# A change to a kernel

A Trainium2 kernel in raw Bass. Each change is traced through the code before it is run; then its result is given, and at the end why.

## The inputs

From the reference program:

~~~python
D_MODEL = 1024
BATCH = 1
SEQ = 128
DEPTH = 2
DEC_BATCH = 1
DEC_SEQ = 512
PAST_LEN = 128
GRID_W = 64
N_HEADS = 8
HEAD_DIM = 64
W_ATT = N_HEADS * HEAD_DIM
NA_ROWS = 8
NA_COLS = 16
NA_SPAN = 2 * NA_COLS
ROPE_BASE = 10000.0
Q_BLOCK = 128
W_CONV = 512
CONV_K = 31
W_POOL = 512
POOL_WINDOWS = (2, 4, 8, 16)
POOL_GROUP = W_POOL // len(POOL_WINDOWS)
W_SGU = 512
SGU_GROUPS = 4
SGU_GROUP_W = W_SGU // SGU_GROUPS
SGU_CHUNK = 128
N_BRANCH = 4
BRANCH_W = 512
N_EXPERTS = 16
EC_CAPACITY = 2
D_EXPERT = 1024
EPS = 1e-6
NEG_INF = -1e30
IN_SIZES = (W_ATT, W_ATT, W_ATT, 2 * W_CONV, W_POOL, W_SGU, W_SGU, N_BRANCH * D_MODEL)
D_IN = sum(IN_SIZES)
IN_SPLITS = tuple(int(s) for s in np.cumsum(IN_SIZES)[:-1])
kernel_name = "hybrid_diffusion_parallel_mixer_step"
_drawn_inputs = setup_inputs
def setup_inputs(seed: int = 0) -> dict:
    key = jax.random.key(seed)
    ks = iter(jax.random.split(key, 40))
    nrm = lambda shape, s: jax.random.normal(next(ks), shape, jnp.float32) * s
    D = D_MODEL
    return {
        'x_prompt': nrm((BATCH, SEQ, D), 1.0),
        'x_sample': nrm((DEC_BATCH, DEC_SEQ, D), 1.0),
        'cache_k': nrm((DEC_BATCH, DEPTH, N_HEADS, PAST_LEN, HEAD_DIM), 1.0),
        'cache_v': nrm((DEC_BATCH, DEPTH, N_HEADS, PAST_LEN, HEAD_DIM), 1.0),
        'c': nrm((DEC_BATCH, D), 1.0),
        'c_ctx': nrm((D,), 1.0),
        'w_ada': nrm((DEPTH, D, 6 * D), 0.5 * D ** -0.5),
        'b_ada': nrm((DEPTH, 6 * D), 0.02),
        'norm1_g': 1.0 + nrm((DEPTH, D), 0.02),
        'w_in': nrm((DEPTH, D, D_IN), D ** -0.5),
        'rpb': nrm((DEPTH, N_HEADS, 2 * NA_ROWS - 1, 2 * NA_COLS - 1), 0.1),
        'conv_w': nrm((DEPTH, CONV_K, W_CONV), CONV_K ** -0.5),
        'conv_b': nrm((DEPTH, W_CONV), 0.02),
        'conv_ln_g': 1.0 + nrm((DEPTH, W_CONV), 0.02),
        'conv_ln_b': nrm((DEPTH, W_CONV), 0.02),
        'pool_w': nrm((DEPTH, len(POOL_WINDOWS), POOL_GROUP, POOL_GROUP), POOL_GROUP ** -0.5),
        'pool_scale': 1.0 + nrm((DEPTH, W_POOL), 0.02),
        'sgu_ln_g': 1.0 + nrm((DEPTH, W_SGU), 0.02),
        'sgu_ln_b': nrm((DEPTH, W_SGU), 0.02),
        'sgu_w': nrm((DEPTH, SGU_GROUPS, SGU_CHUNK, SGU_CHUNK), SGU_CHUNK ** -0.5),
        'sgu_b': 1.0 + nrm((DEPTH, SGU_GROUPS, SGU_CHUNK), 0.02),
        'w_branch': nrm((DEPTH, N_BRANCH, BRANCH_W, D), BRANCH_W ** -0.5),
        'w_out': nrm((DEPTH, D, D), D ** -0.5),
        'norm2_g': 1.0 + nrm((DEPTH, D), 0.02),
        'w_router': nrm((DEPTH, D, N_EXPERTS), D ** -0.5),
        'w1': nrm((DEPTH, N_EXPERTS, D, D_EXPERT), D ** -0.5),
        'w3': nrm((DEPTH, N_EXPERTS, D, D_EXPERT), D ** -0.5),
        'w2': nrm((DEPTH, N_EXPERTS, D_EXPERT, D), D_EXPERT ** -0.5),
        'final_g': 1.0 + nrm((D,), 0.02),
    }
def setup_inputs(seed=0):
    import zlib
    import numpy as np
    out = dict(_drawn_inputs(seed))
    spreads = {}
    factors = {'cache_k': 3.915,
     'cache_v': 3.288,
     'norm1_g': 2.902,
     'rpb': 8.0,
     'conv_b': 7.116,
     'conv_ln_g': 8.0,
     'conv_ln_b': 21.395,
     'pool_scale': 8.0,
     'sgu_ln_g': 8.0,
     'sgu_ln_b': 8.0,
     'sgu_b': 8.0,
     'norm2_g': 6.863,
     'final_g': 7.448}
    for name, (base, spread) in spreads.items():
        noise = np.random.default_rng([zlib.crc32(name.encode()), seed]).standard_normal(out[name].shape)
        drawn = base * np.exp(spread * noise) if base else spread * noise
        out[name] = __import__('jax').numpy.asarray(drawn.astype(out[name].dtype))
    for name, factor in factors.items():
        out[name] = (out[name] * factor).astype(out[name].dtype)
    return out
~~~

## The kernel

This version passes the check below. Parts that the changes do not touch are left out, as marked.

~~~python
from contextlib import ExitStack
import numpy as np
import concourse.bass as bass
from concourse import mybir
F32 = mybir.dt.float32
U32 = mybir.dt.uint32
ALU = mybir.AluOpType
ACT = mybir.ActivationFunctionType
AX = mybir.AxisListType.X
P = 128
LAYERS = 2
D = 1024
KC = D // P
LAT, CTX = 512, 128
TOK = LAT + CTX
HALF = TOK // 2
TT = TOK // P
HEADS, HD = 8, 64
PAIRS = HEADS // 2
GRID_W, ROWS, COLS = 64, LAT // 64, 16
BW = 512
BC = BW // P
# ... lines 23 to 29 left out
NE = 16
CAPL, CAPC = 2 * LAT // NE, 2 * CTX // NE
CAP = CAPL + CAPC
HALVES = 2 * NE
EPS = 1e-6
NEG = -1e30
SLOTS = 3
# ... lines 37 to 53 left out
TILE_AT = [{_t: _n for _n, _t in enumerate(_tiles)} for _tiles in TILES]
# ... lines 55 to 64 left out
EXP_BLOCKS = 6
FIRST_BLOCKS, LOOP_BLOCKS, LAST_BLOCKS = 4, 3 * (HALVES - 2), 2
STAGES = 4
MIX_AT, EXP_AT, _at = [], [], 0
for _l in range(LAYERS):
    MIX_AT.append(_at)
    _at += len(MIX_ORDER[_l]) + (len(NEXT_ADA) if _l == 0 else 0)
    EXP_AT.append(_at)
    _at += EXP_BLOCKS * NE
BLOCK_AT = [{_b: MIX_AT[_l] + _n for _n, _b in enumerate(MIX_ORDER[_l])} for _l in range(LAYERS)]
for _n, _b in enumerate(NEXT_ADA):
    BLOCK_AT[1][_b] = EXP_AT[0] - len(NEXT_ADA) + _n
def tile_count(phase, m):
    return sum(name != "ada" for name, _ in TILES[0][:TILE_AT[0][phase, m] + 1])
def staged_before(l, n):
# ... lines 80 to 85 stand in the diff
SQ_AT, ADD_AT, NORM_AT = {}, {}, {}
_sq = _add = _norm = 0
# ... lines 88 to 94 stand in the diff
PER_LAYER = dict(
    x_stored=16, x_back=16, params_in=16, cache_in=32, ffn_zeroed=32, pads_zero=1,
    tile_done=33, conv_sig=8, conv_in=8, pool_in=8, u_ready=4, zv_ready=5, q_in=8, k_in=8, v_in=8,
    conv_summed=1, conv_mean=1, conv_centred=8, conv_var=1, conv_norm=6, conv_ready=4,
    pool_d=4, poolw_done=4, pool_ready=8, sgu_norm=5, sgu_mixed=4, sgu_ready=4, turned=8, roped=8,
    v_turned=5, v_tok=5, prob_pad=1, bias_built=24,
    s_done=20, s_ready=40, p_exp=40, p_norm=40, p_turned=40, pt_ready=40, o_done=20, o_ready=8,
    gate_done=32, gate_sig=64, br_done=32, br_used=32, out_done=8, x_mixed=16,
# ... lines 103 to 109 stand in the diff
        out[name] = at
        at += n
    return out, at
PAR, NPAR = _layout([("b_ada", 48), ("g1", KC), ("g2", KC), ("conv_b", BC), ("conv_g", BC),
                     ("conv_beta", BC), ("pool_scale", BC), ("conv_w", BC * TAPS), ("router", KC * NE),
                     ("pool_w", BW), ("sgu_w", BW), ("sgu_g", BW), ("sgu_beta", BW), ("sgu_b", BW)])
CON, NCON = _layout([("cos", LAT), ("sin", LAT), ("ident", P), ("ones", P), ("perm", P),
# ... lines 117 to 121 left out
def step_kernel(nc, a):
    with ExitStack() as ctx:
        def sb(name, n):
            return ctx.enter_context(nc.sbuf_tensor(name, [P, n], F32))
        def sem(name):
            return ctx.enter_context(nc.semaphore(name))
        ring = sb("ring", SLOTS * 4096)
# ... lines 129 to 131 left out
        region_b = sb("region_b", 3 * BC * TOK + BC * 656)
        region_r = sb("region_r", 7168)
# ... lines 134 to 136 left out
        sig = sb("sig", 2 * TOK)
        rstd = sb("rstd", 656)
# ... lines 139 to 142 left out
        PS = [ctx.enter_context(nc.psum_tensor(f"ps{i}", [P, 2, 512], F32)) for i in range(4)]
# ... lines 144 to 149 left out
        ones, ident, perm = con("ones", P), con("ident", P), con("perm", P)
        cosT, sinT = con("cos", LAT), con("sin", LAT)
        mod3 = mod[:, :].rearrange("p (c g) -> p c g", g=2)
        msc = mscale[:, :].rearrange("p (n k g) -> p n k g", n=2, g=2)
        sq2 = sq[:, :].rearrange("p (b t) -> p b t", b=2)
# ... lines 155 to 183 left out
        gv = region_x[:, 2560:5120].rearrange("p (t c) -> p t c", t=TT)
        mixed = region_x[:, 1920:2560]
        nmax, rsum, rinv = small[:, 0:2], small[:, 2:4], small[:, 4:6]
        stats6 = small[:, 8:38].rearrange("p (t s) -> p t s", t=TT)
        stats2 = small[:, 38:48].rearrange("p (t s) -> p t s", t=TT)
        vroot = small[:, 48:53]
        merged = region_x[:, :].rearrange("p (k t) -> p k t", k=KC)
        h_tok = region_x[:, :].rearrange("p (t d) -> p t d", t=TT)
        ffn_tok = h_tok
        xs_half = [region_b[0:CAP, b * 512:(b + 1) * 512] for b in range(2)]
        xs_first, xs_rows = region_b[0:CAP, 0:D], region_r[0:CAP, 640:640 + D]
        y_tok = region_b[0:CAP, D:2 * D]
        affT = region_r[0:NE, 1664:2304]
        stage = [region_b[:, 2048:6144], region_b[:, 6144:10240], hT[:, 0:4096], region_x[:, 0:4096]]
        xs = region_r[:, 0:KC * CAP].rearrange("p (k c) -> p k c", k=KC)
        HC = 4 * CAP
        sil = [region_r[:, 3200 + b * HC:3200 + (b + 1) * HC] for b in range(2)]
        xs_next = region_r[:, 3840:3840 + KC * CAP]
        act = region_r[:, 4608:4608 + KC * CAP].rearrange("p (f c) -> p f c", f=KC)
        yT = region_r[:, 5632:5632 + HC].rearrange("p (k c) -> p k c", k=4)
        logit_row = region_r[:, 2560:3200].rearrange("p (b t) -> p b t", b=2)
        affW = region_r[0:NE, 640:1280]
        best = region_r[0:NE, 1280:1280 + CAP]
        best_at = region_r[0:NE, 1408:1408 + CAP]
        aff = rstd[:, 0:80].rearrange("p (t e) -> p t e", t=TT)
        best_raw = region_r[0:NE, 1536:1536 + CAP].bitcast(U32)
# ... lines 210 to 221 stand in the diff
            squared square_used norm_sum var_ready root_ready xr_ready h_ready hc_ready ada_rows ada_row_in ada_turned ada_part_in ada_half mod_sum mod_ready
            tile_done conv_sig conv_in pool_in u_ready zv_ready q_in k_in v_in
            pads_zero conv_summed conv_mean conv_centred conv_var conv_norm conv_ready
            pool_d poolw_done pool_ready sgu_norm sgu_mixed sgu_ready turned roped
            v_turned v_tok prob_pad bias_built
            s_done s_ready p_exp p_norm p_turned pt_ready o_done o_ready
            gate_done gate_sig br_done br_used out_done x_mixed
# ... lines 229 to 235 stand in the diff
            n = {}
            def inc(ins, name=own, by=1):
                n[name] = n.get(name, 0) + by
                ins.then_inc(S[name], by)
                return n[name]
            def link(ins, name=own):
                eng.wait_ge(S[name], inc(ins, name))
            return link, inc
        def needs(eng, l):
            def need(name, n):
                eng.wait_ge(S[name], l * PER_LAYER[name] + n)
            return need
        @block.sync
        def _(sp):
            def load(n, src):
                s = n % SLOTS
                sp.wait_ge(slot_used[s], first_in_slot(n) + 1)
                sp.dma_start(ring[:, s * 4096:(s + 1) * 4096], src).then_inc(slot_loaded[s], 16)
            sp.dma_start(region_m[:, :], a["x0"]).then_inc(start_in, 16)
# ... lines 255 to 263 stand in the diff
                        return a["w_first"][l, n]
                    n -= FIRST_BLOCKS
                    return a["w_exp"][l, n // 3, n % 3] if n < LOOP_BLOCKS else a["w_last"][l, n - LOOP_BLOCKS]
                def load_stage(n):
                    if n >= SLOTS + STAGES:
                        before = EXP_AT[l] + n - STAGES
                        sp.wait_ge(slot_loaded[before % SLOTS], 16 * (first_in_slot(before) + 1))
                    at = (n - SLOTS) % STAGES
                    sp.dma_start(stage[at], expert_block(n)).then_inc(stage_in[at], 16)
# ... lines 273 to 275 left out
                load_stage(SLOTS)
                load_stage(SLOTS + 1)
                if l == 0:
                    for n, b in enumerate(NEXT_ADA):
                        load(BLOCK_AT[1][b], a["w_ada"][n])
                for n in range(SLOTS):
                    load(EXP_AT[l] + n, expert_block(n))
                need("h2_turned", TT)
                load_stage(SLOTS + 2)
# ... lines 285 to 290 stand in the diff
            sp.wait_ge(stored, 16 * KC)
            sp.wait_ge(kv_stored, 2 * 16 * LAYERS)
        @block.tensor
        def _(pe):
# ... lines 295 to 300 left out
            def weights(n, turns=0):
                s = n % SLOTS
                pe.wait_ge(slot_loaded[s], 16 * (first_in_slot(n) + 1 + turns))
                return ring[:, s * 4096:(s + 1) * 4096].rearrange("p (k n) -> p k n", k=KC)
            def read(n):
                pending.append(n % SLOTS)
            def columns(split):
                return ((0, 0, HALF), (1, HALF, TOK)) if split == "half" else ((0, 0, LAT), (1, LAT, TOK))
            def over_partitions(ps, total, ranges, done):
                for b, t0, t1 in ranges:
# ... lines 311 to 318 stand in the diff
            def layer(l):
                need = needs(pe, l)
                block_at = BLOCK_AT[l]
                tile = [0]
                def evacuated(name, m):
# ... lines 324 to 326 left out
                    signal, each = {"pool": ("pool_in", 2), "u": ("u_ready", 1), "v": ("zv_ready", 1), "q": ("q_in", 2),
                                    "k": ("k_in", 2), "val": ("v_in", 2)}[name]
                    return signal, each * (m + 1)
# ... lines 330 to 339 left out
                def project(w, m, split):
# ... lines 341 to 403 left out
                pe.wait_ge(S["square_used"], ADD_AT["conv", l] + BC - 1)
# ... lines 405 to 458 left out
                def scores(u):
# ... lines 460 to 467 left out
                    rows = [slice(hb * HD, (hb + 1) * HD) for hb in range(2)]
# ... lines 469 to 489 left out
                def weigh_values(u):
# ... lines 491 to 497 left out
                    for i, (_, n, src) in enumerate(chunks):
                        for hb in range(2):
                            rows, cols = slice(hb * HD, (hb + 1) * HD), slice((2 * m + hb) * HD, (2 * m + hb + 1) * HD)
# ... lines 501 to 521 left out
                for o, n in enumerate(GATE_ORDER):
                    base = block_at["gate", 2 * n]
                    split = "group" if n == 1 else "half"
# ... lines 525 to 611 left out
                last.then_inc(S["logit_turned"], 1)
# ... lines 613 to 626 left out
                pe.transpose(PS[3][0:CAP, 0, NE:2 * NE], best_at, ident[0:NE, 0:NE]).then_inc(S["best_turned"], 1)
# ... lines 628 to 634 left out
                def turn_rows(g, b=0):
                    if type(g) is int and g < 2:
                        pe.wait_ge(rows_in[0], l * (8 * NE) + 16)
# ... lines 638 to 643 left out
                def turn_y(j):
# ... lines 645 to 649 left out
                    last.then_inc(S["y_turned"], 1)
                def expert_block(n, turns, ps, moving, done):
                    w = weights(EXP_AT[l] + n, turns)
                    for m in range(4):
                        for k in range(KC):
                            for at in range(0, P, WCOLS):
                                z = (m, k, at) == (3, KC - 1, P - WCOLS)
                                ins = (pe.matmul if z else mm)(
                                    ps[at:at + WCOLS, m * CAP:(m + 1) * CAP],
# ... lines 659 to 661 left out
                    read(EXP_AT[l] + n)
                def expert_half(i, n, turns, second):
# ... lines 664 to 667 left out
                    if type(i) is not int or i:
                        need("xs_parked", i)
                    turn_rows(i + 2)
                    if type(i) is not int or i:
                        need("b_used", i)
                    expert_block(n + 1, turns, b_ps, xs, "b_done")
                    if second:
                        turn_y(i - 3)
                        need("act_ready", i - 1)
                        expert_block(n + 2, turns, y_ps, act, "y_done")
                turn_rows(0, 0)
                turn_rows(1, 1)
                expert_half(0, 0, 0, False)
# ... lines 681 to 701 stand in the diff
            for l in range(LAYERS):
                layer(l)
        @block.scalar
        def _(sc):
            sc.dma_start(cond[:, :], a["cond"]).then_inc(cond_in, 16)
            sc.dma_start(consts[:, :], a["consts"]).then_inc(start_in, 16)
            sc.wait_ge(cond_in, 16)
# ... lines 709 to 717 stand in the diff
                sc.activation(ap, ap, ACT.Sqrt).then_inc(S["root_ready"], 1)
            def modulate(l, norm):
                at = KC * NORM_AT["mix" if norm else "in", l]
                sc.wait_ge(S["mod_ready"], 2 * l + norm + 1)
                for k in range(KC):
                    sc.wait_ge(S["xr_ready"], at + k + 1)
                    sc.activation(h[:, k, 0:LAT], h[:, k, 0:LAT], ACT.Identity, scale=msc[:, norm, k, 0:1],
                                  bias=mod3[:, 24 * norm + k, 0:1]).then_inc(S["h_ready"], 1)
# ... lines 726 to 734 left out
            def layer(l):
# ... lines 736 to 768 left out
                for c in range(BC):
# ... lines 770 to 772 left out
                    for b, t0, t1 in ((0, 0, LAT), (1, LAT, TOK)):
                        sc.activation(sig2[:, c % 2, t0:t1], ps[:, b, 0:t1 - t0], ACT.Sigmoid).then_inc(S["conv_sig"], 1)
# ... lines 775 to 803 left out
                sc.activation(rstd[:, 0:CLEN], rstd[:, 0:CLEN], ACT.Sqrt).then_inc(S["root_ready"], 1)
                def pool_out(g):
                    need("poolw_done", g + 1)
                    for b, t0, t1 in ((0, 0, LAT), (1, LAT, TOK)):
                        sc.activation(br_pool[:, g, t0:t1], PS[3][:, b, 0:t1 - t0], ACT.Copy,
                                      scale=par("pool_scale", BC)[:, g:g + 1]).then_inc(S["pool_ready"], 1)
                def by_group(phase, m, dst, ctx_dst, scale, name):
                    ps = tile_of(phase, m)
                    sc.activation(group_major(dst), in_rows(ps[:, 0, :]), ACT.Copy, scale=scale).then_inc(S[name], 1)
# ... lines 813 to 815 left out
                for m in range(PAIRS):
                    by_group("q", m, qs[:, m, 0:LAT], qs[:, m, LAT:TOK], HD ** -0.5, "q_in")
                    if m == 1:
                        root(3 * l + 2, vroot)
                        for c in range(BC):
                            need("conv_norm", 2 + c + 1)
                            sc.activation(br_conv[:, c, 0:CLEN], br_conv[:, c, 0:CLEN], ACT.Silu,
                                          scale=par("conv_g", BC)[:, c:c + 1],
                                          bias=par("conv_beta", BC)[:, c:c + 1]).then_inc(S["conv_ready"], 1)
# ... lines 825 to 837 left out
                def copy_turned(u, hb):
# ... lines 839 to 842 left out
                    if hb == 0:
                        sc.activation(sig[:, TOK:TOK + n * P], PS[2][:, 1, 0:n * P], ACT.Copy).then_inc(S["pt_ready"], 1)
# ... lines 845 to 891 left out
                sc.activation(logit_row, PS[3][:, :, 0:HALF], ACT.Copy).then_inc(S["logit_rows"], 1)
# ... lines 893 to 898 left out
                sc.activation(affT[:, 0:LAT], PS[2][0:NE, 0, :], ACT.Copy).then_inc(S["aff_copied"], 1)
                sc.activation(affT[:, LAT:TOK], PS[2][0:NE, 1, 0:CTX], ACT.Copy).then_inc(S["aff_copied"], 1)
                def h_rows_out(t):
# ... lines 902 to 905 left out
                    sc.dma_start(a["h_tok"][t * P:(t + 1) * P, :], h_tok[:, t, :]).then_inc(S["h2_stored"], 16)
# ... lines 907 to 916 left out
                h_rows_out(4)
                if l + 1 < LAYERS:
# ... lines 919 to 929 stand in the diff
                sc.sem_inc(S["y_scaled"], 2)
                for i in range(HALVES):
# ... lines 932 to 937 left out
                    n = (blocks_of(i)[2] or 0) + SLOTS
                    if SLOTS < n < EXP_BLOCKS * NE:
                        at, slot = (n - SLOTS) % STAGES, (EXP_AT[l] + n) % SLOTS
                        sc.wait_ge(stage_in[at], 16 * (staged_before(l, n) + 1))
                        sc.wait_ge(slot_used[slot], first_in_slot(EXP_AT[l] + n) + 1)
                        sc.activation(ring[:, slot * 4096:(slot + 1) * 4096], stage[at], ACT.Copy)\
# ... lines 944 to 956 stand in the diff
                layer(l)
        @block.vector
        def _(v):
            link, inc = linker(v, "dve_step")
            def add_square(key, k, n):
                v.wait_ge(S["squared"], SQ_AT[key] + k + 1)
                link(v.tensor_tensor(rstd[:, 0:n], rstd[:, 0:n], sq2[:, k % 2, 0:n], ALU.add), "square_used")
            def inverse_root(key, roots):
                v.wait_ge(S["norm_sum"], NORM_AT[key] + 1)
                inc(v.tensor_scalar(rstd[:, 0:TOK].rearrange("p (b t) -> p b t", b=2), PS[2][:, :, 0:HALF],
                                    1.0 / D, EPS, ALU.mult, ALU.add), "var_ready")
                v.wait_ge(S["root_ready"], roots)
                link(v.reciprocal(rstd[:, 0:TOK], rstd[:, 0:TOK]))
            def normalise(key, roots):
                inverse_root(key, roots)
                for k in range(KC):
                    v.tensor_tensor(h[:, k, :], x[:, k, :], rstd[:, 0:TOK], ALU.mult).then_inc(S["xr_ready"], 1)
            def modulation(l, norm, g, raw):
                n0, n1 = (0, 4 * ADA_EARLY[l]) if norm == 0 else (4 * ADA_EARLY[l], 48)
                v.wait_ge(S["mod_sum"], ADA_BLOCKS * l + n1 // 4)
                link(v.tensor_tensor(mod3[:, n0:n1, :], raw[:, n0:n1, :],
                                     par("b_ada", 48)[:, n0:n1].unsqueeze(2).broadcast_to([P, n1 - n0, 2]), ALU.add))
                link(v.scalar_tensor_tensor(msc[:, norm], mod3[:, 24 * norm + 8:24 * norm + 16, :], 1.0,
                                            par(g, KC).unsqueeze(2).broadcast_to([P, KC, 2]), ALU.add, ALU.mult),
                     "mod_ready")
            def layer(l):
                need = needs(v, l)
                if l == 0:
                    for k in range(1, KC):
                        add_square(("in", 0), k, TOK)
                    normalise(("in", 0), 1)
                    need("params_in", 16)
                    modulation(0, 0, "g1", mod3)
                need("pads_zero", 1)
                def conv_input(c):
                    need("conv_sig", 2 * (c + 1))
                    tile = (f"conv{c // 2}", 2 * (c % 2) + 1)
# ... lines 994 to 997 left out
                    v.tensor_tensor(yp[:, 2 * CPAD + LAT:2 * CPAD + TOK], ps[:, 1, 0:CTX], sig2[:, c % 2, LAT:TOK],
                                    ALU.mult).then_inc(S["conv_in"], 1)
# ... lines 1000 to 1013 left out
                for c in range(BC):
                    for b, t0, t1 in ((0, 0, LAT), (1, CCTX, CLEN)):
                        v.scalar_tensor_tensor(br_conv[:, c, t0:t1], PS[3][:, b, 0:t1 - t0], -1.0 / BW,
                                               br_conv[:, c, t0:t1], ALU.mult, ALU.add).then_inc(S["conv_centred"], 1)
# ... lines 1018 to 1081 left out
                def normed(u, hb):
# ... lines 1083 to 1085 left out
                    v.tensor_scalar(prob[:, hb, lo:448], prob[:, hb, lo:448], rinv[:, hb:hb + 1], None,
                                    ALU.mult).then_inc(S["p_norm"], 1)
# ... lines 1088 to 1109 left out
                for o, n in enumerate(GATE_ORDER):
                    for m in range(KC):
# ... lines 1112 to 1116 left out
                        dst = merged[:, m, :] if o == 0 else gate
# ... lines 1118 to 1134 left out
                for m in range(KC):
# ... lines 1136 to 1138 left out
                    if m >= 2:
                        add_square(("mix", l), m - 1, TOK)
                add_square(("mix", l), KC - 1, TOK)
                normalise(("mix", l), 4 * l + 4)
                need("logit_turned", 1)
                v.wait_ge(S["xr_ready"], KC * NORM_AT["mix", l] + KC)
                by_grp = PS[2][:, :, :].rearrange("p b n -> p (b n)")[:, 0:TOK]\
                    .rearrange("p (t g s) -> p t s g", t=TT, g=4)[:, :, 0:NE, :]
                link(v.tensor_reduce(aff, by_grp, AX, ALU.add))
                link(v.tensor_reduce(rt_max, aff, AX, ALU.max))
                link(v.tensor_tensor(aff, aff, rt_max.unsqueeze(2).broadcast_to([P, TT, NE]), ALU.subtract), "logit_sub")
                need("aff_exp", 1)
                link(v.tensor_reduce(rt_sum, aff, AX, ALU.add))
                link(v.reciprocal(rt_sum, rt_sum))
                link(v.tensor_tensor(aff, aff, rt_sum.unsqueeze(2).broadcast_to([P, TT, NE]), ALU.mult), "aff_ready")
                need("aff_copied", 2)
                link(v.tensor_copy(affW, affT))
                for c0, t0, t1, cap in ((0, 0, LAT, CAPL), (CAPL, LAT, TOK, CAPC)):
                    for c in range(c0, c0 + cap, 8):
                        link(v.max(best[:, c:c + 8], affW[:, t0:t1]))
                        link(v.max_index(best_raw[:, c:c + 8], best[:, c:c + 8], affW[:, t0:t1]))
                        if c + 8 < c0 + cap:
                            link(v.match_replace(affW[:, t0:t1], best[:, c:c + 8], affW[:, t0:t1], -1.0))
                link(v.tensor_copy(best_at[:, 0:CAPL], best_raw[:, 0:CAPL]))
                link(v.tensor_scalar(best_at[:, CAPL:CAP], best_raw[:, CAPL:CAP], float(LAT), None, ALU.add), "best_found")
                need("best_turned", 1)
                for half in range(2):
# ... lines 1166 to 1171 stand in the diff
                    need("y_done", j + 1)
                    need("y_turned", j + 1)
                    v.tensor_copy(flat(yT), PS[1][:, 0, 0:HC]).then_inc(S["y_copied"], 1)
                def to_ring(m):
                    n = m + SLOTS
                    if n >= EXP_BLOCKS * NE:
                        return
                    at, slot = (n - SLOTS) % STAGES, (EXP_AT[l] + n) % SLOTS
                    v.wait_ge(stage_in[at], 16 * (staged_before(l, n) + 1))
                    v.wait_ge(slot_used[slot], first_in_slot(EXP_AT[l] + n) + 1)
                    v.tensor_copy(ring[:, slot * 4096:(slot + 1) * 4096], stage[at]).then_inc(slot_loaded[slot], 16)
                v.sem_inc(S["y_copied"], 1)
# ... lines 1184 to 1186 left out
                for i in range(HALVES):
                    e, half = divmod(i, 2)
                    need("rows_turned", i + 3)
# ... lines 1190 to 1195 stand in the diff
                        inc(v.tensor_tensor(sil[0], PS[0][:, 1, 0:HC], sil[0], ALU.mult), "b_used")
                    elif e < NE - 1:
                        need("xs_parked", i + 1)
                        v.tensor_copy(flat(xs), xs_next).then_inc(S["xs_ready"], 2)
                    to_ring(w3)
                    if e:
                        copy_y(i - 2)
# ... lines 1203 to 1221 stand in the diff
            for l in range(LAYERS):
                layer(l)
            inverse_root(("in", LAYERS), 4 * LAYERS + 1)
            for k in range(KC):
                v.scalar_tensor_tensor(h[:, k, :], x[:, k, :], con("final_g", KC)[:, k:k + 1], rstd[:, 0:TOK],
                                       ALU.mult, ALU.mult).then_inc(out_ready, 1)
        @block.gpsimd
        def _(g):
            g.wait_ge(start_in, 16 * 2)
            link, inc = linker(g, "pool_step")
            def ada_sum(l, n, raw):
                g.wait_ge(S["ada_part_in"], ADA_BLOCKS * l + n + 1)
                link(g.tensor_tensor(ada_part[:, :, 0:2, :], ada_part[:, :, 0:2, :], ada_part[:, :, 2:4, :], ALU.add),
                     "ada_half")
                g.tensor_tensor(raw[:, 4 * n:4 * n + 4, :], ada_part[:, :, 0, :], ada_part[:, :, 1, :],
                                ALU.add).then_inc(S["mod_sum"], 1)
            def modulate_context(l, norm):
                at = KC * NORM_AT["mix" if norm else "in", l]
                g.wait_ge(S["mod_ready"], 2 * l + norm + 1)
                for k in range(KC):
                    g.wait_ge(S["xr_ready"], at + k + 1)
                    g.tensor_scalar(h[:, k, LAT:TOK], h[:, k, LAT:TOK], msc[:, norm, k, 1:2],
                                    mod3[:, 24 * norm + k, 1:2], ALU.mult, ALU.add).then_inc(S["hc_ready"], 1)
# ... lines 1245 to 1253 stand in the diff
                first = ADA_EARLY[l] + 2
                early = sums.index(ADA_EARLY[l])
                for n in sums[:early]:
                    ada_sum(l, n, mod3)
                modulate_context(l, 0)
                for n in sums[early:sums.index(first)]:
                    ada_sum(l, n, mod3)
                for c in range(BC):
                    w = 2 << c
                    if c == 1:
                        ada_sum(l, first, mod3)
# ... lines 1265 to 1267 left out
                    for d in range(c + 1):
                        dst = (psum_a, psum_b)[d % 2]
                        width -= 1 << d
                        link(g.tensor_tensor(dst[:, 0:width], src[:, 0:width], src[:, 1 << d:(1 << d) + width], ALU.add))
                        src = dst
                    off = PPAD - w // 2
                    edge = con("edge", 64)[:, c * 16:(c + 1) * 16]
                    for t0, n in ((0, LAT), (PCTX - PPAD, CTX)):
                        for e, at in enumerate((off + t0, off + t0 + n - 8)):
                            link(g.tensor_tensor(src[:, at:at + 8], src[:, at:at + 8], edge[:, e * 8:(e + 1) * 8], ALU.mult))
# ... lines 1278 to 1286 left out
                for head in range(HEADS):
# ... lines 1288 to 1293 left out
                    for var in range(3):
                        at = WIDE // 3 - 8 * var
                        g.tensor_tensor(
                            bias_m[:, head % 2, var, :].rearrange("p (g r j) -> p g r j", g=4, r=ROWS),
                            bias_w[:, :, at:at + 32].rearrange("p r (g j) -> p g r j", g=4),
                            mask[:, var, :].rearrange("p (g j) -> p g j", g=4).unsqueeze(2).broadcast_to([P, 4, ROWS, 8]),
                            ALU.add).then_inc(S["bias_built"], 1)
# ... lines 1301 to 1308 left out
                need("h2_stored", 16 * TT)
# ... lines 1310 to 1316 left out
                def split_rows(n):
                    e = min(n, HALVES - 1) // 2
                    g.wait_ge(rows_in[e % 2], l * (8 * NE) + 16 * (e // 2 + 1))
                    need("rows_turned", n if n > 2 else 1)
# ... lines 1321 to 1327 stand in the diff
                                                 out_offset=bass.IndirectOffsetOnAxis(ap=slot_row[:, e:e + 1], axis=0))\
                                .then_inc(rows_added[0], 16)
                        return
                    need("y_scaled", j + 3)
                    g.indirect_dma_start(out=a["ffn_rows"], in_=y_tok[:, half * 512:(half + 1) * 512], in_offset=None,
                                         compute_op=ALU.add,
                                         out_offset=bass.IndirectOffsetOnAxis(ap=slot_half[:, j:j + 1], axis=0))\
                        .then_inc(rows_added[half], 16)
# ... lines 1336 to 1338 left out
                for i in range(HALVES):
                    n = i + 3
                    if n < HALVES + 2:
                        split_rows(n)
                        if n % 2 and n // 2 + 1 < NE:
# ... lines 1344 to 1351 stand in the diff
    return min(max(cb * COLS - COLS // 2, 0), GRID_W - 2 * COLS)
def attention_units():
# ... lines 1354 to 1362 left out
def _constants():
    half, nf = HD // 2, HD // 4
    inv = (1.0 / (10000.0 ** (np.arange(nf) / nf))).astype(np.float32)
    tok = np.arange(LAT).reshape(ROWS, 8, 8).transpose(1, 0, 2).reshape(-1)
    out = np.zeros((P, NCON), np.float32)
    cos, sin = np.zeros((HD, LAT), np.float32), np.zeros((HD, LAT), np.float32)
    perm = np.zeros((P, P), np.float32)
    for part, pos in ((0, tok // GRID_W), (1, tok % GRID_W)):
        ang = (pos[:, None].astype(np.float32) * inv[None, :]).astype(np.float32)
        for s in range(2):
            rows = slice(part * half + s * nf, part * half + (s + 1) * nf)
            cos[rows] = np.cos(ang).T
            sin[rows] = np.sin(ang).T * (1 if s else -1)
# ... lines 1376 to 1380 left out
    for var, cb in enumerate((0, 1, 3)):
        col = cb * COLS + qcol
        start = np.clip(col - COLS // 2, 0, GRID_W - COLS)
        key = span_start(cb) + np.arange(32)
# ... lines 1385 to 1405 left out
def kernel(**inputs):
# ... lines 1407 to 1409 left out
    L = LAYERS
    tokens = np.concatenate([i["x_sample"][0], i["x_prompt"][0]], 0)
    w_in = i["w_in"]
    conv = w_in[:, :, 1536:2560].reshape(L, D, 2, BC, P)[:, :, ::-1].transpose(0, 1, 3, 2, 4).reshape(L, D, 1024)
# ... lines 1414 to 1432 left out
    w_exp = w_exp[:, 2:HALVES]
    params = np.zeros((L, P, NPAR), np.float32)
    row = lambda v: np.broadcast_to(v.reshape(L, 1, -1), (L, P, v[0].size))
    for name, value in (
# ... lines 1437 to 1439 left out
            ("conv_w", i["conv_w"].reshape(L, TAPS, BC, P).transpose(0, 3, 2, 1).reshape(L, P, -1)),
            ("router", i["w_router"].reshape(L, KC, P, NE).transpose(0, 2, 1, 3).reshape(L, P, -1)),
# ... lines 1442 to 1447 left out
    wide = np.zeros((L, HEADS, 15, 31 + 2 * 24), np.float32)
    wide[..., 24:55] = i["rpb"]
    q = np.arange(P)
    qrow, qcol = (q // 8) % 8, (q // 64) * 8 + q % 8
    at_row = np.arange(ROWS)[None, :] - qrow[:, None] + 7
    at_col = np.arange(WIDE)[None, :] - 16 - qcol[:, None] + 15 + 24
    bias = wide[:, :, at_row[:, :, None], at_col[:, None, :]]
    arrays = {
        "x0": tokens.T.reshape(KC, P, TOK).transpose(1, 0, 2).reshape(P, -1),
        "cond": np.concatenate([np.stack([i["c"][0], i["c_ctx"]], -1).reshape(KC, P, 2).transpose(1, 0, 2)
# ... lines 1458 to 1463 stand in the diff
    arrays = {k: np.ascontiguousarray(v) for k, v in arrays.items()}
    nc = bacc.Bacc("TRN2", target_bir_lowering=False, num_devices=1)
    a = {k: nc.dram_tensor(f"in_{k}", v.shape, F32, kind="ExternalInput").ap() for k, v in arrays.items()}
    a["x_store"] = nc.dram_tensor("x_store", (P, KC * TOK), F32, kind="Internal").ap()
    a["h_rows"] = nc.dram_tensor("h_rows", (2 * TOK, D // 2), F32, kind="Internal").ap()
    a["h_tok"] = a["h_rows"].rearrange("(t b) d -> t (b d)", b=2)
    a["ffn_rows"] = nc.dram_tensor("ffn_rows", (2 * TOK, D // 2), F32, kind="Internal").ap()
    a["ffn_tok"] = a["ffn_rows"].rearrange("(t b) d -> t (b d)", b=2)
    a["ffn"] = a["ffn_rows"].rearrange("(t p b) d -> p t (b d)", p=P, b=2)
    for name, shape in (("y", (P, KC, TOK)), ("new_k", (L, P, PAIRS, CTX)), ("new_v", (L, CTX, BW))):
        a[name] = nc.dram_tensor(f"out_{name}", shape, F32, kind="ExternalOutput").ap()
# ... lines 1475 to 1479 left out
    return (np.ascontiguousarray(y[LAT:][None]), np.ascontiguousarray(y[:LAT][None]),
            np.ascontiguousarray(new_k), np.ascontiguousarray(new_v))
~~~

## The check

Each version is built for the chip and then run in the instruction-level simulator with its race detector on. The run must end, and the outputs must be finite and agree with the reference within bounds. A version can fail by a data race, a semaphore race, a deadlock, NaN or inf, wrong values, a read of memory that it has not written, or a refusal by the build. The simulator fills memory that was never written with NaN and refuses most reads of bytes that still belong to an earlier tile. The race detector takes semaphore waits and drains, with what follows from them, as order. Queue order serves between TensorE's matmuls and transposes, except in the row-tile case below; on another engine it does not order a compute instruction's write after an earlier compute instruction's read, whatever the distance. It also counts as data races, when nothing orders them, two engines on one PSUM bank and 32-partition quadrant, reads included; two matmuls from different row tiles of one tiling mode into one bank and quadrant; and two Pool instructions in which different Q7 cores both read or both write the same 16 partitions, the cores being counted from each operand's start partition. A wait on an engine's compute instruction covers its earlier compute instructions. Most reads of SBUF or PSUM bytes last written under another tensor's name are refused, padding included.

## Change 1, to the kernel above

~~~diff
--- before.py
+++ after.py
@@ -80,6 +80,7 @@
     return l * -(-(EXP_BLOCKS * NE - SLOTS - (n - SLOTS) % STAGES) // STAGES) + (n - SLOTS) // STAGES
 def blocks_of(i):
     return [2 * i, 2 * i + 1, None] if i < 2 else [FIRST_BLOCKS + 3 * (i - 2) + b for b in range(3)]
+TAIL = [("A", k) for k in range(4)] + [("B", k) for k in range(4)] + [("AB", k) for k in range(4, KC)]
 def first_in_slot(n):
     return n // SLOTS
 SQUARES = [("in", 0), ("conv", 0), ("mix", 0), ("in", 1), ("conv", 1), ("mix", 1), ("in", 2)]
@@ -88,7 +89,7 @@
 for _key in SQUARES:
     SQ_AT[_key], ADD_AT[_key] = _sq, _add
     _sq += BC if _key[0] == "conv" else KC
-    _add += (BC if _key[0] == "conv" else KC) - 1
+    _add += 3 if _key[0] == "conv" or _key[0] == "in" and _key[1] else KC - 1
     if _key[0] != "conv":
         NORM_AT[_key] = _norm
         _norm += 1
@@ -103,7 +104,7 @@
     logits=1, logit_rows=1, logit_turned=1, logit_sub=1, aff_exp=1, aff_ready=1, aff_turned=1, aff_copied=2,
     best_found=1, best_turned=1, slot_ready=1, h2_turned=5, h2_tok=5, h2_stored=80,
     rows_turned=34, rows_split=32, xs_parked=32, xs_ready=32, a_done=32, b_done=32, b_used=32, sil_ready=32, act_ready=32,
-    y_done=32, y_copied=33, y_turned=33, y_scaled=34, ffn_in0=16, ffn_in1=16, ffn_turned=8, ffn_added=16)
+    y_done=32, y_copied=33, y_turned=33, y_scaled=34, ffn_in0=16, ffn_in1=16, ffn_turned=12, ffn_added=24, half_added=3)
 def _layout(parts):
     at, out = 0, {}
     for name, n in parts:
@@ -210,12 +211,16 @@
         slot_gate = rstd[0:CAP, 80:80 + NE]
         slot_half = rstd[0:CAP, 112:112 + 2 * NE].bitcast(U32)
         slot_row = rstd[0:CAP, 144:144 + NE].bitcast(U32)
+        last_at = rstd[0:CAP, 160:161]
+        token_no, place = region_r[0:CAP, 2560:3200], region_r[0:CAP, 1664:2304]
+        half_sum = sig[:, TOK:2 * TOK]
         rt_max, rt_sum = small[:, 56:61], small[:, 61:66]
         slot_loaded = [sem(f"slot_loaded{i}") for i in range(SLOTS)]
         slot_used = [sem(f"slot_used{i}") for i in range(SLOTS)]
         stage_in = [sem(f"stage_in{i}") for i in range(STAGES)]
         start_in, cond_in, cond_ready = sem("start_in"), sem("cond_in"), sem("cond_ready")
         stored, kv_stored, bias_in = sem("stored"), sem("kv_stored"), sem("bias_in")
+        place_in, place_ready = sem("place_in"), sem("place_ready")
         rows_in, rows_added = [sem("rows_in0"), sem("rows_in1")], [sem("rows_added0"), sem("rows_added1")]
         out_ready = sem("out_ready")
         names = """x_stored x_back params_in cache_in ffn_zeroed dve_step pool_step
@@ -229,7 +234,7 @@
             logits logit_rows logit_turned logit_sub aff_exp aff_ready aff_turned aff_copied
             best_found best_turned slot_ready h2_turned h2_tok h2_stored
             rows_turned rows_split xs_parked xs_ready a_done b_done b_used sil_ready act_ready
-            y_done y_copied y_turned y_scaled ffn_in0 ffn_in1 ffn_turned ffn_added""".split()
+            y_done y_copied y_turned y_scaled ffn_in0 ffn_in1 ffn_turned ffn_added half_added""".split()
         S = {n: sem(n) for n in names}
         block = ctx.enter_context(nc.Block())
         def linker(eng, own):
@@ -255,9 +260,6 @@
             for slot in range(SLOTS):
                 sp.sem_inc(slot_used[slot], 1)
             for l in range(LAYERS):
-                if l:
-                    for half in range(2):
-                        sp.wait_ge(S[f"ffn_in{half}"], 16 * l)
                 need = needs(sp, l)
                 def expert_block(n):
                     if n < FIRST_BLOCKS:
@@ -285,6 +287,12 @@
                 need("h2_stored", 16 * TT)
                 for n in range(SLOTS + 3, EXP_BLOCKS * NE):
                     load_stage(n)
+                last = EXP_AT[l] + EXP_BLOCKS * NE - 2
+                sp.wait_ge(slot_loaded[last % SLOTS], 16 * (first_in_slot(last) + 1))
+                for half, each in enumerate((16 * (NE - 1), 16)):
+                    sp.wait_ge(rows_added[half], (l + 1) * each)
+                    sp.dma_start(ffn_tok[:, :, half * 512:(half + 1) * 512], a["ffn"][:, :, half * 512:(half + 1) * 512])\
+                        .then_inc(S[f"ffn_in{half}"], 16)
             for k in range(KC):
                 sp.wait_ge(out_ready, k + 1)
                 sp.dma_start(a["y"][:, k, :], h[:, k, :]).then_inc(stored, 16)
@@ -311,8 +319,17 @@
                     last = (pe.matmul if b else mm)(ps[:, b, 0:t1 - t0], ones, total[:, t0:t1], start=True, stop=True)
                 last.then_inc(done, 1)
             def norm_sum(key):
-                pe.wait_ge(S["square_used"], ADD_AT[key] + KC - 1)
-                over_partitions(PS[2], rstd, columns("half"), S["norm_sum"])
+                if key[0] == "mix" or key[1] == 0:
+                    pe.wait_ge(S["square_used"], ADD_AT[key] + KC - 1)
+                    over_partitions(PS[2], rstd, columns("half"), S["norm_sum"])
+                    return
+                pe.wait_ge(S["half_added"], 3 * key[1])
+                for b, t0, t1 in columns("half"):
+                    pe.matmul(PS[2][:, b, 0:t1 - t0], ones, rstd[:, t0:t1], start=True, stop=False)
+                pe.wait_ge(S["square_used"], ADD_AT[key] + 3)
+                for b, t0, t1 in columns("half"):
+                    last = pe.matmul(PS[2][:, b, 0:t1 - t0], ones, half_sum[:, t0:t1], start=False, stop=True)
+                last.then_inc(S["norm_sum"], 1)
             def h_chunk(where, l, k):
                 pe.wait_ge(S["h_ready"], KC * NORM_AT[where, l] + k + 1)
                 pe.wait_ge(S["hc_ready"], KC * NORM_AT[where, l] + k + 1)
@@ -681,21 +698,38 @@
                 expert_half(1, 2, 0, False)
                 with pe.Fori(2, HALVES) as i:
                     expert_half(i, FIRST_BLOCKS, i - 2, True)
+                def tail(step):
+                    kind, k = TAIL[step]
+                    ps = PS[step % 2 * 2]
+                    if step >= 2:
+                        need("ffn_added", 2 * (step - 1))
+                    elif step:
+                        need("xs_parked", HALVES)
+                    else:
+                        need("b_used", HALVES)
+                    if "B" in kind:
+                        need("y_scaled", HALVES + 1 + k // 4)
+                        chunk = y_tok[:, k * P:(k + 1) * P]
+                        pe.wait_ge(place_ready, l + 1)
+                        for b, t0, t1 in columns("group"):
+                            last = pe.matmul(ps[:, b, 0:t1 - t0], chunk, place[:, t0:t1], start=True, stop=kind == "B")
+                    if "A" in kind:
+                        need(f"ffn_in{k // 4}", 16)
+                        for t in range(TT):
+                            out, rows = ps[:, t // 4, (t % 4) * P:(t % 4 + 1) * P], ffn_tok[:, t, k * P:(k + 1) * P]
+                            last = pe.transpose(out, rows, ident) if kind == "A" else \
+                                pe.matmul(out, rows, ident, start=False, stop=t >= 3)
+                    last.then_inc(S["ffn_turned"], 1)
                 for b in range(LAST_BLOCKS):
+                    if b:
+                        for step in range(4):
+                            tail(step)
                     turn_y(HALVES - 3 + b)
                     need("act_ready", HALVES)
                     expert_block(FIRST_BLOCKS + LOOP_BLOCKS + b, 0, y_ps, act, "y_done")
                 turn_y(HALVES - 1)
-                need("xs_parked", HALVES)
-                for k in range(KC):
-                    if k % 4 == 0:
-                        need(f"ffn_in{k // 4}", 16)
-                    if k >= 2:
-                        need("ffn_added", 2 * (k - 1))
-                    for t in range(TT):
-                        last = pe.transpose(PS[k % 2][:, t // 4, (t % 4) * P:(t % 4 + 1) * P],
-                                            ffn_tok[:, t, k * P:(k + 1) * P], ident)
-                    last.then_inc(S["ffn_turned"], 1)
+                for step in range(4, len(TAIL)):
+                    tail(step)
                 assert not pending
                 norm_sum(("in", l + 1))
             pe.wait_ge(cond_ready, 1)
@@ -709,9 +743,12 @@
             sc.activation(cond[:, :], cond[:, :], ACT.Silu).then_inc(cond_ready, 1)
             sc.wait_ge(start_in, 16 * 2)
             def square(key, k, src, n):
-                if k >= 3:
-                    sc.wait_ge(S["square_used"], ADD_AT[key] + k - 2)
-                dst = sq2[:, k % 2, 0:n] if k else rstd[:, 0:n]
+                halves = key[0] == "in" and key[1]
+                if halves and k in (3, 5):
+                    sc.wait_ge(S["half_added"], 3 * (key[1] - 1) + (1 if k == 3 else 3))
+                elif k >= 7 if halves else k >= 3:
+                    sc.wait_ge(S["square_used"], ADD_AT[key] + (1 if halves else k - 2))
+                dst = half_sum[:, 0:n] if halves and k == 4 else sq2[:, k % 2, 0:n] if k else rstd[:, 0:n]
                 sc.activation(dst, src, ACT.Square).then_inc(S["squared"], 1)
             def root(var, ap):
                 sc.wait_ge(S["var_ready"], var)
@@ -919,11 +956,15 @@
                     for n in range(4, ADA_EARLY[1]):
                         ada_rows_in(l + 1, n, PS[1], ada_row_next)
                         ada_parts_in(l + 1, n, PS[1])
+                need("logit_turned", 1)
+                sc.dma_start(token_no, a["token_no"]).then_inc(place_in, 16)
                 def scale_y(j):
                     e, half = divmod(j, 2)
                     need("y_turned", j + 2)
-                    if e:
-                        sc.wait_ge(rows_added[0], l * (16 * NE) + 16 * e)
+                    if (e, half) == (NE - 1, 1):
+                        sc.wait_ge(rows_added[1], 16 * (l + 1))
+                    elif e:
+                        sc.wait_ge(rows_added[0], l * (16 * (NE - 1)) + 16 * e)
                     sc.activation(y_tok[:, half * 512:(half + 1) * 512], PS[3][0:CAP, 0, :], ACT.Copy,
                                   scale=slot_gate[:, e:e + 1]).then_inc(S["y_scaled"], 1)
                 need("slot_ready", 1)
@@ -944,13 +985,8 @@
                             .then_inc(slot_loaded[slot], 16)
                 for j in range(HALVES - 3, HALVES):
                     scale_y(j)
-                need("h2_stored", 16 * TT)
-                for half, each in enumerate((16 * NE, 16)):
-                    sc.wait_ge(rows_added[half], (l + 1) * each)
-                    sc.dma_start(ffn_tok[:, :, half * 512:(half + 1) * 512], a["ffn"][:, :, half * 512:(half + 1) * 512])\
-                        .then_inc(S[f"ffn_in{half}"], 16)
                 for k in range(KC):
-                    need("ffn_added", 2 * (k + 1))
+                    need("ffn_added", 2 * (k + 5))
                     square(("in", l + 1), k, x[:, k, :], TOK)
                 root(3 * l + 4, rstd[:, 0:TOK])
             for l in range(LAYERS):
@@ -1166,6 +1202,7 @@
                     link(v.tensor_scalar(slot_half.rearrange("p (e b) -> p e b", b=2)[:, :, half],
                                          PS[3][0:CAP, 0, NE:2 * NE], 2.0, float(half), ALU.mult, ALU.add))
                 link(v.tensor_copy(slot_row, PS[3][0:CAP, 0, NE:2 * NE]))
+                v.tensor_copy(last_at, PS[3][0:CAP, 0, 2 * NE - 1:2 * NE])
                 link(v.tensor_copy(slot_gate, PS[3][0:CAP, 0, 0:NE]), "slot_ready")
                 flat = lambda t: t.rearrange("p k c -> p (k c)")
                 def copy_y(j):
@@ -1190,6 +1227,9 @@
                     v.tensor_copy(xs_next[:, half * HC:(half + 1) * HC], PS[2][:, 0, 0:HC]).then_inc(S["xs_parked"], 1)
                     w1, w3, w2 = blocks_of(i)
                     to_ring(w1)
+                    if i == 3:
+                        v.wait_ge(place_in, 16 * (l + 1))
+                        v.tensor_scalar(place, token_no, last_at, None, ALU.is_equal).then_inc(place_ready, 1)
                     need("b_done", i + 1)
                     need("sil_ready", i + 1)
                     if half == 0:
@@ -1203,19 +1243,23 @@
                     if half:
                         link(v.tensor_tensor(flat(act)[:, HC:2 * HC], PS[0][:, 1, 0:HC], sil[1], ALU.mult), "b_used")
                         v.tensor_copy(flat(act)[:, 0:HC], sil[0]).then_inc(S["act_ready"], 2)
-                for j in range(HALVES - 2, HALVES):
-                    copy_y(j)
-                for k in range(KC):
-                    need("ffn_turned", k + 1)
+                copy_y(HALVES - 2)
+                def add_later_square(k):
+                    v.wait_ge(S["squared"], SQ_AT["in", l + 1] + k + 1)
+                    link(v.tensor_tensor(half_sum, half_sum, sq2[:, k % 2, 0:TOK], ALU.add), "square_used")
+                for step, (kind, k) in enumerate(TAIL):
+                    need("ffn_turned", step + 1)
                     for g, (b, t0, t1) in enumerate(((0, 0, LAT), (1, LAT, TOK))):
-                        link(v.scalar_tensor_tensor(x[:, k, t0:t1], PS[k % 2][:, b, 0:t1 - t0], mod3[:, 40 + k, g:g + 1],
-                                                    x[:, k, t0:t1], ALU.mult, ALU.add), "ffn_added")
-                    if k >= 2:
-                        add_square(("in", l + 1), k - 1, TOK)
+                        link(v.scalar_tensor_tensor(x[:, k, t0:t1], PS[step % 2 * 2][:, b, 0:t1 - t0],
+                                                    mod3[:, 40 + k, g:g + 1], x[:, k, t0:t1], ALU.mult, ALU.add), "ffn_added")
+                    if step == 3:
+                        copy_y(HALVES - 1)
+                    if k >= 6:
+                        add_later_square(k - 1)
                 if l + 1 < LAYERS:
                     v.wait_ge(S["params_in"], 16 * (l + 2))
                     modulation(l + 1, 0, "g1", mod_next)
-                add_square(("in", l + 1), KC - 1, TOK)
+                add_later_square(KC - 1)
                 if l + 1 < LAYERS:
                     normalise(("in", l + 1), 4 * l + 5)
             v.wait_ge(start_in, 16 * 2)
@@ -1245,9 +1289,7 @@
             def layer(l):
                 need = needs(g, l)
                 if l:
-                    g.wait_ge(S["y_turned"], l * PER_LAYER["y_turned"])
-                    for half, each in enumerate((16 * NE, 16)):
-                        g.wait_ge(rows_added[half], l * each)
+                    g.wait_ge(S["ffn_turned"], l * PER_LAYER["ffn_turned"])
                 link(g.memset(ypad, 0.0))
                 g.memset(zp, 0.0).then_inc(S["pads_zero"], 1)
                 sums = list(range(0 if l == 0 else ADA_EARLY[l], ADA_BLOCKS))
@@ -1321,7 +1363,7 @@
                     g.tensor_copy(xs_half[0], xs_rows[:, n % 2 * 512:(n % 2 + 1) * 512]).then_inc(S["rows_split"], 1)
                 def add_rows(j):
                     e, half = divmod(j, 2)
-                    if e < NE - 1:
+                    if e < NE - 2:
                         if half:
                             need("y_scaled", j + 3)
                             g.indirect_dma_start(out=a["ffn_tok"], in_=y_tok, in_offset=None, compute_op=ALU.add,
@@ -1344,8 +1386,10 @@
                             fetch_rows(n // 2 + 1)
                     if i >= 3:
                         add_rows(i - 3)
-                for j in range(HALVES - 3, HALVES):
-                    add_rows(j)
+                add_rows(HALVES - 3)
+                for k in range(1, 4):
+                    g.wait_ge(S["squared"], SQ_AT["in", l + 1] + k + 1)
+                    link(g.tensor_tensor(rstd[:, 0:TOK], rstd[:, 0:TOK], sq2[:, k % 2, 0:TOK], ALU.add), "half_added")
             for l in range(LAYERS):
                 layer(l)
 def span_start(cb):
@@ -1458,6 +1502,7 @@
                                 .reshape(P, -1), np.zeros((P, 30), np.float32)], 1),
         "consts": consts, "params": params, "bias": bias,
         "w_mix0": w_mix[0], "w_mix1": w_mix[1], "w_ada": w_ada, "w_exp": w_exp, "w_first": w_first, "w_last": w_last,
+        "token_no": np.broadcast_to(np.arange(TOK, dtype=np.float32), (CAP, TOK)),
         "ck": i["cache_k"][0].reshape(L, PAIRS, 2, P, HD).transpose(0, 2, 4, 1, 3).reshape(L, P, PAIRS, P),
         "cv": i["cache_v"][0].transpose(0, 2, 1, 3).reshape(L, P, BW),
     }
~~~

### Trace

1. The hunks, in order.
- `TAIL`: 12 steps, 0-3 ("A",0..3), 4-7 ("B",0..3), 8-11 ("AB",4..7).
- `_add`: 3 for later "in" keys. `PER_LAYER`: `ffn_turned` 12, `ffn_added` 24, `half_added` 3.
- New views: `last_at` (rstd 160), `token_no` (region_r 2560:3200), `place` (region_r 1664:2304), `half_sum` (sig TOK:2*TOK). New semaphores: `place_in`, `place_ready`, `half_added`.
- SP: the waits on `ffn_in` at layer start go; the `ffn_tok` loads move here.
- PE: `norm_sum` is split in two for later "in" keys; `tail` uses PS[0] and PS[2].
- ACT: new guards in `square`, the `token_no` load, the `scale_y` waits, and squares at `ffn_added` 2*(k+5).
- DVE: `last_at`, `place`, the tail additions, `add_later_square`.
- Pool: layer start waits on `ffn_turned`; expert 14 is added in halves, expert 15 not at all; three additions into rstd.
- Host: array `token_no`.

2. Counts of the scatter. `add_rows(j)` stops at j=29. Experts 0..13 give 14 increments of 16 on `rows_added[0]`, and j=28 gives the 15th; j=29 gives one on `rows_added[1]`. SP expects `16 * (NE - 1)` = 240 and 16 per layer. `scale_y(30)` waits for 240 and `scale_y(31)` for `rows_added[1]`, so each half of `y_tok` is rewritten only after its DMA has read it. These agree.

3. Does the early tail deadlock? Steps 0-3 need `ffn_in0`, hence `rows_added[0]` 240, hence `y_scaled` 31, hence `scale_y(28)` and `y_turned` 30. `turn_y(28)` ran in the loop at i=31. SP also waits for block 94 in its slot, and DVE copies it at i=31 (`w1`=91, n=94). Nothing waits on something later. Block 94 sits in stage (94-3)%4=3, which is region_x, so this same wait also closes the overwrite of stage 3 by `ffn_tok`.

4. The placed expert. `last_at` is column 2*NE-1 of PS[3], expert 15's token per slot, with LAT already added for context. `place` compares 640 token numbers with a [80,1] scalar. The matmul contracts 80 slots: `y_tok` chunk [80,128] against `place` [80,512] and [80,128], one bank each. For "AB", `start=True, stop=False` is followed by row matmuls with `start=False`; t=0..3 lie in bank 0 and t=4 in bank 1, all covered by the first write. `y_scaled` 33 means `scale_y(30)` is done and 34 means `scale_y(31)`, the right halves for k<4 and k>=4. The arithmetic holds. `token_no` is loaded after `logit_turned`, when PE has read `logit_row`.

5. Squares at the layer end. k=0 goes to rstd, k=1,2,3 to sq2[1],[0],[1], k=4 to `half_sum`, k=5,6,7 to sq2[1],[0],[1]. k=3 waits for `half_added` 3l+1 (k=1 read), k=5 for 3l+3 (k=3 read, k=2 too, so k=6 is safe), k=7 for the first DVE add (k=5 read). DVE adds k=5,6,7, three increments, matching `_add`. Square k waits for `ffn_added` 2*(k+5): 10 at k=0 is step 4, 16 at k=3 is step 7, 18 at k=4 is step 8, 24 at k=7 is step 11. Each is the step that finishes x[:, k].

6. Is rstd free when square 0 writes it? Pool's DMAs that read `slot_row` and `slot_half` are complete, as `scale_y(31)` waited for `rows_added[1]`. `scale_y(31)` itself reads `slot_gate[:, 15:16]`, rstd column 95, on ACT. Square 0, also on ACT, then waits for `ffn_added` 10. That comes from step 4, ("B",0), where PE asks `need("y_scaled", HALVES + 1 + k // 4)` = 33, only `scale_y(30)`. Value 34 is first asked at step 8. `copy_y(31)` and `turn_y(31)` come before `scale_y(31)` and cannot cover it. The write of rstd[:, 0:640] after that read rests on ACT queue order alone, which the check does not accept for a write after a read.

7. Banks in the tail. `ps = PS[step % 2 * 2]`: even steps use PS[0], odd steps PS[2]. Step 2 waits for `ffn_added` 2, step 3 for 4, step 11 for 20, so steps 0..9 have been read. `copy_y` uses PS[1] and `scale_y` PS[3], which are other banks. Step 0 has `b_used` 32 and step 1 `xs_parked` 32, which free PS[0] and PS[2] after the experts. Within the tail each reuse is closed.

8. Who guards PS[2] after step 11? The next PE call is `norm_sum(("in", l + 1))`. For l=0 it takes the new branch: `pe.wait_ge(S["half_added"], 3 * key[1])`, value 3, then `pe.matmul(PS[2][:, b, 0:t1 - t0], ones, rstd[:, t0:t1], start=True, stop=False)` for b=0 and 1. `half_added` 3 follows squares 0..3, hence `ffn_added` 16, step 7. Step 11 had already required 20. So this wait does not reach `ffn_added` 24.

9. Does another wait stand between them? DVE reads step 11's result from PS[2] only after `need("ffn_turned", 12)`, which PE raises on step 11's last matmul. After that matmul PE goes to `assert not pending`, a Python check, and into `norm_sum`. The `square_used` wait, ADD_AT+3, which follows the final DVE add and would cover the reads, comes only after the first pair of matmuls. In the old code `square_used` stood before any write of PS[2], and the old transposes used PS[0] and PS[1].

10. Consequence for step 11. The 320-column matmuls into banks 0 and 1 of PS[2] have no order against the two `scalar_tensor_tensor` reads for k=7. By the Trainium skill's PSUM page, a TensorE write and a VectorE read on one bank and quadrant must be separated by a semaphore. Here they overlap in bytes too; a fast PE would also put column sums into x[:, 7, :].

11. Removed waits. Pool's layer start now waits for `ffn_turned` 12, which follows `y_scaled` 34 and both `rows_added`, so `ypad` is free. SP's dropped `ffn_in` waits guard accesses whose lines are left out, and nothing is decided on them.

12. Weighing: counts, placement and square buffers hold. The unordered PS[2] overwrite after step 11 is present on every schedule, first at the end of layer 0. The rstd write after `scale_y(31)` is a second unordered pair, reached slightly earlier. Both are of one kind, and the detector should report one before any values are compared.

Verdict before the run: it fails with a data race (chance of passing: 4 in 100).

### Result

The version failed with a data race.

~~~text
RaceCondition: Single-core race (core 0)
WRITE(rstd) without proper synchronization with prior op READ(rstd) which is Activation instruction #386, but this WRITE is only synchronized with Activation instructions through #385.
Prior Instruction I-7757 : ACT Activation wait:S[rows_added1]>=16 out=[dt.float32@region_b_set+1536:[[10304, 80], [1, 512]]] in=[dt.float32@ps3_set:[[1024, 80], [1, 512]], 0, dt.float32@rstd_set+95:[[656, 80], [1, 1]], 0] func=ActivationFunctionType.Copy  update:S[y_scaled]++1
Current Instruction I-7759 : ACT Activation wait:S[ffn_added]>=10 out=[dt.float32@rstd_set:[[656, 128], [1, 640]]] in=[dt.float32@region_m_set:[[5120, 128], [1, 640]], 0, 1, 0] func=ActivationFunctionType.Square  update:S[squared]++1
~~~

## Trying a fix

Step 6 found it: I-7757 is `scale_y(31)`, reading rstd+95, and I-7759 is square 0, writing rstd after only `ffn_added` 10. ACT must wait for `y_scaled` 34. Steps 8 to 10 found the PS[2] twin, closed in `norm_sum` by waiting for all 24 `ffn_added`.

~~~diff
--- before.py
+++ after.py
@@ -325,4 +325,5 @@
                     return
                 pe.wait_ge(S["half_added"], 3 * key[1])
+                pe.wait_ge(S["ffn_added"], PER_LAYER["ffn_added"] * key[1])
                 for b, t0, t1 in columns("half"):
                     pe.matmul(PS[2][:, b, 0:t1 - t0], ones, rstd[:, t0:t1], start=True, stop=False)
@@ -986,4 +987,5 @@
                 for j in range(HALVES - 3, HALVES):
                     scale_y(j)
+                need("y_scaled", HALVES + 2)
                 for k in range(KC):
                     need("ffn_added", 2 * (k + 5))
~~~

`y_scaled` 34 is raised by `scale_y(31)` itself, so square 0 follows its read. `ffn_added` 24 per layer follows both reads of step 11, before PE overwrites PS[2]. Neither wait depends on what it holds back: the squares that DVE needs by step 11 need no `norm_sum`. The remaining risk is a hidden fault at the layer boundary, where the SP waits on `ffn_in` were dropped beside lines left out. Chance of passing: 80 in 100.

The patched version passed the check.

The run confirms both waits together; neither was run alone, and the patched version was not run on a chip. The patch cures both faults. It gives up the overlap of `norm_sum`'s first matmul pair with DVE's last `ffn_added` reads, while that pair still comes before the `square_used` wait. PE could instead ask for `y_scaled` 34 at step 4, which would hold the "B" steps back behind `scale_y(31)`.

## Why change 1 failed

The check's text decides the `rstd` pair: outside TensorE, queue order does not put a compute instruction's write after an earlier compute instruction's read. Before the change Pool scattered the last half of expert 15 only after `y_scaled` 34, and ACT waited for that scatter on `rows_added` before squaring.

The `PS[2]` pair falls under the check's rule for two engines on one bank and quadrant. It was protected by `square_used` before the sum and by a tail that left `PS[2]` alone.

For the `rstd` pair, the Trainium skill calls ScalarE's queue strict FIFO. That alone does not settle when a pointer scale is read relative to the next write, so harm on a chip is unclear. The `PS[2]` pair crosses engines, and the Trainium skill's PSUM page makes such an overlap a real collision. Neither was run on a chip.

The trace in hindsight. The forecast was right, and step 6 decided the reported fault. Steps 8 to 10 followed a second fault in `PS[2]`. The message does not report it, since the first fault stopped the run; the patched version closes it, but no run tested it alone.

Step 11 says "follows `y_scaled` 34 and both `rows_added`, so `ypad` is free". Both orderings hold: step 8 asks for `y_scaled` 34, and the "A" and "AB" steps ask for `ffn_in0` and `ffn_in1`. The lines placing `ypad` are left out, so the conclusion was not proved from the print; the patched version keeps the same Pool wait, which bears it out for the check. Step 11 also left the dropped `ffn_in` waits open for left-out lines; the patched version keeps them dropped, which settles that doubt for the check.

To carry over. When an early part of a tail is moved ahead of the last producer step, recompute which completion count each later buffer reuse really inherits, including small operands such as a scale column inside a large scratch tensor. Do the same for the PSUM tile that the next phase writes after the last step.
